# A change to a kernel

A Trainium2 kernel in Tile for eight cores. Each change is traced through the code before it is run; then its result is given, and at the end why.

## The inputs

From the reference program:

~~~python
D_MODEL = 1024
BATCH = 1
SEQ = 256
DEPTH = 2
HEAD_DIM = 64
MOBA_HEADS = 8
MOBA_BLOCK = 256
MOBA_TOPK = 3
SB_HEADS = 8
MLA_HEADS = 8
MLA_Q_LORA = 256
MLA_KV_LORA = 128
MLA_NOPE = 64
MLA_ROPE = 32
MLA_V = 64
MLA_QK = MLA_NOPE + MLA_ROPE
ROPE_THETA = 500000.0
PARTIAL_ROT = HEAD_DIM // 4
Q_BLOCK = 128
D_FF = 2816
N_BRANCH = 3
BRANCH_W = 512
N_SUB = 3
EPS = 1e-6
MOBA_W = MOBA_HEADS * HEAD_DIM
SB_W = SB_HEADS * HEAD_DIM
SPLIT_1 = 3 * MOBA_W
SPLIT_2 = SPLIT_1 + 3 * SB_W
SPLIT_3 = SPLIT_2 + MLA_Q_LORA
SPLIT_4 = SPLIT_3 + MLA_KV_LORA
SPLIT_5 = SPLIT_4 + MLA_ROPE
N_IN = SPLIT_5 + N_BRANCH * D_MODEL
kernel_name = 'hybrid_moba_stickbreak_mla_macaron'
_drawn_inputs = setup_float32
def setup_float32(seed: int = 0) -> dict:
    key = jax.random.key(0)
    ks = jax.random.split(key, 20)
    f32 = jnp.float32
    nrm = lambda k, shape, fan: jax.random.normal(k, shape, f32) * fan ** -0.5
    return {
        'x': jax.random.normal(ks[0], (BATCH, SEQ, D_MODEL), f32),
        'c': jax.random.normal(ks[1], (BATCH, D_MODEL), f32),
        'ada_w': 0.2 * nrm(ks[2], (DEPTH, D_MODEL, N_SUB * 3 * D_MODEL), D_MODEL),
        'ada_b': 0.01 * jax.random.normal(ks[3], (DEPTH, N_SUB * 3 * D_MODEL), f32),
        'norm_pre': 1.0 + 0.05 * jax.random.normal(ks[4], (DEPTH, N_SUB, D_MODEL), f32),
        'norm_post': 1.0 + 0.05 * jax.random.normal(ks[5], (DEPTH, N_SUB, D_MODEL), f32),
        'ffn_w_gate': nrm(ks[6], (DEPTH, 2, D_MODEL, D_FF), D_MODEL),
        'ffn_w_up': nrm(ks[7], (DEPTH, 2, D_MODEL, D_FF), D_MODEL),
        'ffn_w_down': nrm(ks[8], (DEPTH, 2, D_FF, D_MODEL), D_FF),
        'mix_w_in': nrm(ks[9], (DEPTH, D_MODEL, N_IN), D_MODEL),
        'mix_b_gate': 0.1 * jax.random.normal(ks[10], (DEPTH, N_BRANCH, D_MODEL), f32),
        'mla_q_norm': 1.0 + 0.05 * jax.random.normal(ks[11], (DEPTH, MLA_Q_LORA), f32),
        'mla_w_uq': nrm(ks[12], (DEPTH, MLA_Q_LORA, MLA_HEADS * MLA_QK), MLA_Q_LORA),
        'mla_kv_norm': 1.0 + 0.05 * jax.random.normal(ks[13], (DEPTH, MLA_KV_LORA), f32),
        'mla_w_ukv': nrm(ks[14], (DEPTH, MLA_KV_LORA, MLA_HEADS * (MLA_NOPE + MLA_V)), MLA_KV_LORA),
        'mix_w_branch': nrm(ks[15], (DEPTH, N_BRANCH, BRANCH_W, D_MODEL), BRANCH_W),
        'mix_w_out': nrm(ks[16], (DEPTH, D_MODEL, D_MODEL), D_MODEL),
    }
def setup_float32(seed=0):
    import zlib
    import numpy as np
    out = dict(_drawn_inputs(seed))
    spreads = {}
    factors = {'mla_q_norm': 4.768}
    for name, (base, spread) in spreads.items():
        noise = np.random.default_rng([zlib.crc32(name.encode()), seed]).standard_normal(out[name].shape)
        drawn = base * np.exp(spread * noise) if base else spread * noise
        out[name] = __import__('jax').numpy.asarray(drawn.astype(out[name].dtype))
    for name, factor in factors.items():
        out[name] = (out[name] * factor).astype(out[name].dtype)
    return out
def setup_inputs():
    return {k: jnp.asarray(v).astype(jnp.bfloat16) for k, v in setup_float32(0).items()}
~~~

## The kernel

This version passes the check below.

~~~python
import numpy as np
import ml_dtypes
from concourse import mybir
import concourse.bass as bass
from contextlib import ExitStack
BF = mybir.dt.bfloat16
F32 = mybir.dt.float32
I32 = mybir.dt.int32
ALU = mybir.AluOpType
AF = mybir.ActivationFunctionType
AX = mybir.AxisListType
RANKS = ("core_a", "core_b", "hbm")
RG = [list(range(8))]
D = 1024
T = 128
KT = 8
EPS = 1e-6
THETA = 500000.0
GCLAMP = -40.0
NEG = -1e30
WINDOW = 4
def input_shard_spec():
    return {
        "c": (None, RANKS),
        "ada_w": (None, RANKS, None),
        "ffn_w_gate": (None, None, None, RANKS),
        "ffn_w_up": (None, None, None, RANKS),
        "ffn_w_down": (None, None, RANKS, None),
        "mix_b_gate": (None, None, RANKS),
        "mla_w_uq": (None, None, RANKS),
        "mla_w_ukv": (None, None, RANKS),
        "mix_w_branch": (None, None, None, RANKS),
        "mix_w_out": (None, RANKS, None),
    }
def _tables():
    pos = np.arange(256, dtype=np.float32)
    def angles(n):
        inv = np.power(np.float32(THETA), -np.arange(0, n, 2, dtype=np.float32) / np.float32(n))
        return (pos[:, None] * inv[None, :]).astype(np.float32)
    ap, am = angles(16), angles(32)
    cosp = np.concatenate([np.cos(ap), np.cos(ap)], 1).T
    sinp = np.concatenate([-np.sin(ap), np.sin(ap)], 1).T
    cosm = np.concatenate([np.cos(am), np.cos(am)], 1).T
    sinm = np.concatenate([-np.sin(am), np.sin(am)], 1).T
    tab = np.zeros((128, 256), np.float32)
    tab[0:16] = sinp
    tab[32:48] = sinp
    tab[64:96] = cosm
    tab[96:128] = sinm
    return tab, np.ascontiguousarray(cosp.astype(np.float32))
def kernel(tc, ins, outs):
    with tc.manual_schedule():
        _body(tc, ins, outs)
def _body(tc, ins, outs):
    nc = tc.nc
    V, A, P, G, SP = nc.vector, nc.scalar, nc.tensor, nc.gpsimd, nc.sync
    out = outs[0]
    A.preload_act_table_set("natural_log_exp_and_others")
    ii = np.arange(128)
    ident_np = np.eye(128, dtype=np.float32)
    ones_np = np.ones((128, 128), np.float32)
    causal_np = np.where(ii[None, :] <= ii[:, None], 0.0, NEG).astype(np.float32)
    strict_np = np.where(ii[None, :] < ii[:, None], 0.0, NEG).astype(np.float32)
    cst_np = np.concatenate([ident_np, ones_np, causal_np, strict_np], 1).astype(ml_dtypes.bfloat16)
    tab_np, cosp_np = _tables()
    cst_d = nc.inline_tensor(cst_np, name="cst_bf16")
    tab_d = nc.inline_tensor(tab_np, name="rope_tab")
    cosp_d = nc.inline_tensor(cosp_np, name="rope_cosp")
    pid = SP.partition_id()
    with ExitStack() as es:
        one = es.enter_context(tc.tile_pool(name="one", bufs=1))
        wk = es.enter_context(tc.tile_pool(name="wk", bufs=1))
        pp = es.enter_context(tc.tile_pool(name="pp", bufs=8, space=bass.MemoryType.PSUM))
        def ps(shape, dt=F32):
            return pp.tile(shape, dt, name="ps", tag="ps")
        chain = []
        def load(dst, src):
            d = SP.dma_start(out=dst, in_=src)
            chain.append(d)
            if len(chain) > WINDOW:
                tc.add_manual_dep(d.ins, chain[-1 - WINDOW].ins.name,
                                  mybir.DependencyInfo(mybir.DependencyClass.Sync, mybir.DependencyReason.DATA),
                                  reason="bounds the queue that an exchange waits behind")
        c_t = one.tile([128, 1], BF, name="c_t")
        A.dma_start(out=c_t[:], in_=ins["c"][0, :].rearrange("(p o) -> p o", o=1))
        ada = {}
        def load_ada(l, s):
            if s == 0:
                ada[l] = one.tile([128, 9216], BF, name="ada", tag="ada")
            for j in range(s * 4, s * 4 + 4):
                load(ada[l][:, j * 768:(j + 1) * 768], ins["ada_w"][l, :, j * 768:(j + 1) * 768])
        load_ada(0, 0)
        cst = one.tile([128, 4, 128], BF, name="cst")
        A.dma_start(out=cst[:].rearrange("p a b -> p (a b)"), in_=cst_d[:, :])
        ident, ones, causal, strict = (cst[:, i, :] for i in range(4))
        vin = []
        for i in range(2):
            t = one.tile([128, 128], BF, name=f"vin{i}")
            A.dma_start(out=t[0:72, :], in_=ins["ada_b"][i, :].rearrange("(r f) -> r f", f=128))
            src = ins["norm_pre"] if i == 0 else ins["norm_post"]
            A.dma_start(out=t[72:120, :], in_=src[:, :, :].rearrange("l s (k f) -> (l s k) f", f=128))
            vin.append(t)
        A.dma_start(out=vin[0][120:126, :], in_=ins["mix_b_gate"][:, :, :].rearrange("l n f -> (l n) f"))
        A.dma_start(out=vin[1][120:124, :], in_=ins["mla_q_norm"][:, :].rearrange("l (k f) -> (l k) f", f=128))
        A.dma_start(out=vin[1][124:126, :], in_=ins["mla_kv_norm"][:, :])
        xn_in = []
        for h in range(2):
            t = one.tile([128, D], BF, name=f"xin{h}", tag=f"bx{h}")
            load(t[:], ins["x"][0, h * 128:(h + 1) * 128, :])
            xn_in.append(t)
        xo_in = one.tile([32, D], BF, name="xo_in")
        for h in range(2):
            load(xo_in[h * 16:(h + 1) * 16, :], ins["x"][0, bass.ds(pid * 16 + h * 128, 16), :])
        wg, wu, wd = {}, {}, {}
        def load_gu(l, f):
            wg[l, f] = one.tile([128, KT, 352], BF, name="wg", tag=f"wg{(l * 2 + f) % 3}")
            wu[l, f] = one.tile([128, KT, 352], BF, name="wu", tag=f"wu{(l * 2 + f) % 3}")
            for w, nm in ((wg, "ffn_w_gate"), (wu, "ffn_w_up")):
                src = ins[nm][l, f].rearrange("(k p) c -> p k c", p=128)
                for k in range(0, KT, 2):
                    load(w[l, f][:, k:k + 2, :], src[:, k:k + 2, :])
        def load_d(l, f):
            wd[l, f] = one.tile([128, 3, D], BF, name="wd", tag=f"wd{(l * 2 + f) % 3}")
            V.memset(wd[l, f][0:32, 2, :], 0.0)
            for m in range(2):
                load(wd[l, f][:, m, :], ins["ffn_w_down"][l, f, m * 128:(m + 1) * 128, :])
            load(wd[l, f][32:128, 2, :], ins["ffn_w_down"][l, f, 256:352, :])
        wqk, wr, wl, wgt, wb1, wb2, wo, wuq, wukv = ({} for _ in range(9))
        def load_mix(l):
            w_in = ins["mix_w_in"][l].rearrange("(k p) c -> p k c", p=128)
            wuq[l] = one.tile([128, 2, 128], BF, name=f"wuq{l}")
            load(wuq[l][:, :, 0:96], ins["mla_w_uq"][l].rearrange("(k p) c -> p k c", p=128))
            wukv[l] = one.tile([128, 128], BF, name=f"wukv{l}")
            load(wukv[l][:], ins["mla_w_ukv"][l])
            wl[l] = one.tile([128, KT, 416], BF, name=f"wl{l}")
            for k in range(0, KT, 2):
                load(wl[l][:, k:k + 2, :], w_in[:, k:k + 2, 3072:3488])
            wqk[l] = one.tile([128, KT, 3, 2, 64], BF, name=f"wqk{l}")
            for t in range(3):
                for b in range(2):
                    load(wqk[l][:, :, t, b, :], w_in[:, :, bass.ds(pid * 64 + (b * 1536 + t * 512), 64)])
            wgt[l] = one.tile([128, KT, 3, 128], BF, name=f"wgt{l}")
            for n in range(3):
                for k in range(0, KT, 4):
                    load(wgt[l][:, k:k + 4, n, :], w_in[:, k:k + 4, bass.ds(pid * 128 + (3488 + n * 1024), 128)])
            wb1[l] = one.tile([128, 8, 128], BF, name=f"wb1{l}")
            wb2[l] = one.tile([64, 8, 128], BF, name=f"wb2{l}")
            for n in range(2):
                load(wb1[l][n * 64:(n + 1) * 64, :, :], ins["mix_w_branch"][l, n].rearrange("(r p) c -> p r c", p=64))
            load(wb2[l][:], ins["mix_w_branch"][l, 2].rearrange("(r p) c -> p r c", p=64))
            wo[l] = one.tile([128, D], BF, name=f"wo{l}")
            load(wo[l][:], ins["mix_w_out"][l])
        def prep_mix(l):
            wr[l] = one.tile([128, KT, 128], BF, name=f"wr{l}")
            for k in range(2):
                V.tensor_scalar(wuq[l][:, k, 0:96], wuq[l][:, k, 0:96], vec[1][:, 120 + l * 2 + k:121 + l * 2 + k],
                                96.0 ** -0.5, ALU.mult, ALU.mult)
            V.tensor_scalar(wukv[l][:], wukv[l][:], vec[1][:, 124 + l:125 + l], None, ALU.mult)
            V.tensor_copy(wuq[l][:, :, 96:112], wuq[l][:, :, 80:96])
            V.tensor_copy(wuq[l][:, :, 112:128], wuq[l][:, :, 64:80])
            V.tensor_copy(wr[l][:, :, 64:96], wl[l][:, :, 384:416])
            V.tensor_copy(wr[l][:, :, 96:112], wl[l][:, :, 400:416])
            V.tensor_copy(wr[l][:, :, 112:128], wl[l][:, :, 384:400])
            for t in range(2):
                V.memset(wr[l][:, :, t * 32 + 16:t * 32 + 32], 0.0)
                V.tensor_copy(wr[l][:, :, t * 32:t * 32 + 8], wqk[l][:, :, t, 0, 8:16])
                V.tensor_copy(wr[l][:, :, t * 32 + 8:t * 32 + 16], wqk[l][:, :, t, 0, 0:8])
        load_gu(0, 0)
        load_ada(0, 1)
        load_d(0, 0)
        tab = one.tile([128, 256], F32, name="tab")
        load(tab[:], tab_d[:, :])
        cosp = one.tile([16, 256], F32, name="cosp")
        load(cosp[:], cosp_d[:, :])
        load_mix(0)
        load_ada(0, 2)
        load_gu(0, 1)
        load_d(0, 1)
        hrec = [one.tile([128, 8, 128], BF, name=f"hrec{h}") for h in range(2)]
        yrec = [one.tile([128, 8, 128], BF, name=f"yrec{h}") for h in range(2)]
        yg1 = [one.tile([128, 8, T], BF, name=f"yga{h}") for h in range(2)]
        yg2 = [one.tile([64, 8, T], BF, name=f"ygb{h}") for h in range(2)]
        frec = [one.tile([128, D], BF, name=f"frec{h}") for h in range(2)]
        mrec = [one.tile([128, 8, n], F32, name=f"mrec{i}") for i, n in enumerate((24, 24, 24, 72))]
        shared = [t[:] for t in hrec + yrec + yg1 + yg2 + frec + mrec]
        cc = es.enter_context(tc.collective(replica_groups=RG, shared_outs=shared, sems=40))
        sem_i = [0]
        def next_sem():
            sem_i[0] += 1
            return cc.sems[sem_i[0] - 1]
        def send(dst, src, **kw):
            s = next_sem()
            inc = cc.remote_dma_broadcast_einops(dst, src, remote_sem=s, **kw)
            cc.wait_inc(s, inc, acquire=[dst])
        pe = [0.0]
        def mm(o, lhsT, rhs, start=True, stop=True, n=128):
            P.matmul(o, lhsT=lhsT, rhs=rhs, start=start, stop=stop)
            pe[0] += 0.055 if n > 32 else 0.025
        def tr(o, i, idn):
            P.transpose(o, i, idn)
            pe[0] += 0.06
        eps = one.tile([128, 1], F32, name="eps")
        V.memset(eps[:], EPS)
        vec = []
        def sigmoid_exp(dst, src, e):
            A.activation(e, src, AF.Exp, scale=-1.0)
            A.activation(e, e, AF.Ln, bias=1.0)
            A.activation(dst, e, AF.Exp, scale=-1.0)
        cact = one.tile([128, 1], BF, name="cact")
        cc0 = one.tile([128, 1], F32, name="cc0")
        V.tensor_scalar(cc0[:], c_t[:], GCLAMP, None, ALU.max)
        ce = one.tile([128, 1], F32, name="ce")
        csg = one.tile([128, 1], F32, name="csg")
        sigmoid_exp(csg[:], cc0[:], ce[:])
        V.tensor_tensor(cact[:], csg[:], c_t[:], ALU.mult)
        bgate = one.tile([128, 6], F32, name="bgate")
        def vectors():
            for i in range(2):
                pt = ps([128, 128], BF)
                tr(pt[:, 0:126], vin[i][0:126, :], ident[0:126, 0:126])
                t = one.tile([128, 126], F32, name=f"vec{i}")
                V.tensor_copy(t[:], pt[:, 0:126])
                vec.append(t)
            V.tensor_copy(bgate[:], vec[0][:, 120:126])
            for l in range(2):
                for s in (0, 2):
                    o = 72 + (l * 3 + s) * 8
                    V.tensor_scalar(vec[1][:, o:o + 8], vec[1][:, o:o + 8], 0.5, None, ALU.mult)
        mod = [one.tile([128, 72], F32, name=f"mod{l}") for l in range(2)]
        Sx = [one.tile([128, 24], F32, name=f"Sx{l}") for l in range(2)]
        Gx = [one.tile([128, 24], F32, name=f"Gx{l}") for l in range(2)]
        def ada_mm(i, l, j0, j1):
            n = j1 - j0
            pm = ps([128, 512])
            for j in range(n):
                mm(pm[:, j:j + 1], ada[l][:, (j0 + j) * 128:(j0 + j + 1) * 128], cact[:])
            ms = one.tile([128, n], F32, name=f"ms{i}")
            V.tensor_copy(ms[:], pm[:, 0:n])
            send(mrec[i][:], ms[:], repeat="R p f -> S p R f")
        def ada_fin(i, l, j0, j1):
            V.tensor_reduce(mod[l][:, j0:j1], mrec[i][:].rearrange("p r j -> p j r"), AX.X, ALU.add)
            V.tensor_tensor(mod[l][:, j0:j1], mod[l][:, j0:j1], vec[l][:, j0:j1], ALU.add)
            for s in range(j0 // 24, j1 // 24):
                o = 72 + (l * 3 + s) * 8
                V.scalar_tensor_tensor(Sx[l][:, s * 8:s * 8 + 8], mod[l][:, s * 24 + 8:s * 24 + 16], 1.0,
                                       vec[0][:, o:o + 8], ALU.add, ALU.mult)
                V.scalar_tensor_tensor(Gx[l][:, s * 8:s * 8 + 8], mod[l][:, s * 24 + 16:s * 24 + 24], 1.0,
                                       vec[1][:, o:o + 8], ALU.add, ALU.mult)
        def rsqrt(dst, src, scale):
            A.activation(dst, src, AF.Ln, scale=scale, bias=eps[:])
            A.activation(dst, dst, AF.Exp, scale=-0.5)
        x_own = [one.tile([128, KT, 16], F32, name=f"x_own{h}") for h in range(2)]
        h0 = [None, None]
        def first_h():
            ss = wk.tile([128, 2], F32, name="ss0")
            r = wk.tile([128, 2], F32, name="ss1")
            pt = []
            for h in range(2):
                junk = wk.tile([128, D], BF, name="junk", tag=f"ysrc{h}")
                A.activation(junk[:], xn_in[h][:], AF.Square, accum_out=ss[:, h:h + 1])
            rsqrt(r[:], ss[:], 1.0 / D)
            for h in range(2):
                xs = xn_in[h]
                V.tensor_scalar(xs[:], xs[:], r[:, h:h + 1], None, ALU.mult)
                p = [ps([128, 4, 128], BF), ps([128, 4, 128], BF)]
                for k in range(KT):
                    tr(p[k % 2][:, k // 2, :], xs[:, k * 128:(k + 1) * 128], ident)
                pt.append(p)
            po = ps([128, KT, 32], BF)
            for k in range(KT):
                tr(po[:, k, :], xo_in[:, k * 128:(k + 1) * 128], ident[0:32, 0:32])
            for h in range(2):
                V.tensor_copy(x_own[h][:], po[:, :, h * 16:(h + 1) * 16])
            ada_fin(0, 0, 0, 24)
            for h in range(2):
                ht = one.tile([128, KT, T], BF, name=f"h0{h}", tag=f"h0{h}")
                for k in range(KT):
                    sc, sh = Sx[0][:, k:k + 1], mod[0][:, k:k + 1]
                    if k % 2:
                        A.activation(ht[:, k, :], pt[h][1][:, k // 2, :], AF.Identity, bias=sh, scale=sc)
                    else:
                        V.tensor_scalar(ht[:, k, :], pt[h][0][:, k // 2, :], sc, sh, ALU.mult, ALU.add)
                h0[h] = lambda k, ht=ht: ht[:, k, :]
        def send_partial(h, py):
            ysrc = wk.tile([128, 8, KT, 16], BF, name="ysrc", tag=f"ysrc{h}")
            for i in range(2):
                o = ysrc[:, :, i * 4:(i + 1) * 4, :].rearrange("p s k t -> p k s t")
                s = py[i][:].rearrange("p k (s t) -> p k s t", t=16)
                if i:
                    A.activation(o, s, AF.Copy)
                else:
                    V.tensor_copy(o, s)
            send(yrec[h][:], ysrc[:].rearrange("p s k t -> p s (k t)"), rearrange="R p S f -> S p R f")
        def ffn(h, l, f, hk):
            cols = (0, 128, 224)
            gc = wk.tile([128, 3, T], F32, name="gc", tag=f"gc{h}")
            sg = wk.tile([128, 3, T], F32, name="sg", tag=f"sg{h}")
            a = wk.tile([128, 3, T], BF, name="act", tag=f"act{h}")
            for m in range(3):
                pg = ps([128, T])
                for k in range(KT):
                    mm(pg[:], wg[l, f][:, k, cols[m]:cols[m] + 128], hk(k), k == 0, k == KT - 1)
                V.tensor_scalar(gc[:, m, :], pg[:], GCLAMP, None, ALU.max)
                sigmoid_exp(sg[:, m, :], gc[:, m, :], sg[:, m, :])
                yield 0.0
            for m in range(3):
                V.tensor_tensor(sg[:, m, :], gc[:, m, :], sg[:, m, :], ALU.mult)
                pu = ps([128, T])
                for k in range(KT):
                    mm(pu[:], wu[l, f][:, k, cols[m]:cols[m] + 128], hk(k), k == 0, k == KT - 1)
                V.tensor_tensor(a[:, m, :], sg[:, m, :], pu[:], ALU.mult)
                yield 0.0 if m < 2 else 0.5
            py = [ps([128, 4, T]), ps([128, 4, T])]
            for kd in range(KT):
                for m in range(3):
                    mm(py[kd // 4][:, kd % 4, :], wd[l, f][:, m, kd * 128:(kd + 1) * 128], a[:, m, :], m == 0, m == 2)
            send_partial(h, py)
        def sumsq(dst, sq):
            for k in range(KT):
                mm(dst, ones, sq[:, k, :], k == 0, k == KT - 1, n=16)
        def bc_t(vecap):
            return vecap.unsqueeze(2).to_broadcast([128, KT, 16])
        def bc_k(vecap):
            return vecap.unsqueeze(1).to_broadcast([128, KT, 16])
        def norm(h, l, s, last):
            yield 2.7
            py = ps([128, KT, 16])
            for r in range(8):
                mm(py[:].rearrange("p k t -> p (k t)"), ident, yrec[h][:, r, :], r == 0, r == 7)
            sq = wk.tile([128, KT, 16], BF, name="sq", tag=f"sq{h}")
            A.activation(sq[:], py[:], AF.Square)
            yg = wk.tile([128, KT, 16], F32, name="yg", tag=f"yg{h}")
            V.tensor_tensor(yg[:], py[:], bc_t(Gx[l][:, s * 8:s * 8 + 8]), ALU.mult)
            yield 0.5
            pq = ps([128, 16])
            sumsq(pq[:], sq)
            r = wk.tile([128, 16], F32, name="rn", tag=f"rn{h}")
            rsqrt(r[:], pq[:], 1.0 / D)
            V.tensor_tensor(yg[:], yg[:], bc_k(r[:]), ALU.mult)
            x = x_own[h]
            if last:
                xo = wk.tile([128, KT, 16], BF, name="xo", tag=f"sq{h}")
                V.tensor_tensor(xo[:], x[:], yg[:], ALU.add)
                yield 0.9
                pt = ps([16, KT, 128], BF)
                for k in range(KT):
                    tr(pt[:, k, :], xo[:, k, :], ident)
                fs = wk.tile([16, KT, 128], BF, name="fs", tag=f"ysrc{h}")
                V.tensor_copy(fs[:, 0:4, :], pt[:, 0:4, :])
                A.activation(fs[:, 4:8, :], pt[:, 4:8, :], AF.Copy)
                send(frec[h][:], fs[:].rearrange("p k f -> p (k f)"), repeat="R t f -> S (R t) f")
                SP.dma_start(out=out[0, h * 128:(h + 1) * 128, :], in_=frec[h][:])
                return None
            V.tensor_tensor(x[:], x[:], yg[:], ALU.add)
            l2, s2 = (l, s + 1) if s < 2 else (l + 1, 0)
            sq = wk.tile([128, KT, 16], BF, name="sq", tag=f"sq{h}")
            A.activation(sq[:], x[:], AF.Square)
            xs = wk.tile([128, KT, 16], F32, name="xsm", tag=f"xsm{h}")
            V.tensor_tensor(xs[:], x[:], bc_t(Sx[l2][:, s2 * 8:s2 * 8 + 8]), ALU.mult)
            yield 1.7
            pq = ps([128, 16])
            sumsq(pq[:], sq)
            r = wk.tile([128, 16], F32, name="rn", tag=f"rn{h}")
            rsqrt(r[:], pq[:], 1.0 / D)
            V.tensor_tensor(xs[:], xs[:], bc_k(r[:]), ALU.mult)
            hs = wk.tile([128, KT, 16], BF, name="hs", tag=f"hs{h}")
            V.tensor_tensor(hs[:], xs[:], bc_t(mod[l2][:, s2 * 24:s2 * 24 + 8]), ALU.add)
            send(hrec[h][:], hs[:].rearrange("p k t -> p (k t)"), repeat="R p f -> S p R f")
            yield 2.9
            return lambda k: hrec[h][:, :, k * 16:(k + 1) * 16]
        kT, kM, vN, vM = {}, {}, {}, {}
        gth = {}
        def mix1(h, l, hk):
            tok = slice(h * 128, (h + 1) * 128)
            def w1(shape, dt, nm):
                return wk.tile(shape, dt, name=nm, tag=f"{nm}_{h}")
            if h == 0:
                prep_mix(l)
            pk, pl = ps([128, T]), ps([128, 2, T])
            for i, o in ((2, pk[:]), (0, pl[:, 0, :]), (1, pl[:, 1, :])):
                for k in range(KT):
                    mm(o, wl[l][:, k, i * 128:(i + 1) * 128], hk(k), k == 0, k == KT - 1)
                if i == 2:
                    csk = w1([128, T], BF, "csk")
                    A.activation(csk[:], pk[:], AF.Square)
                yield 0.0
            csq = w1([128, 2, T], BF, "csq")
            A.activation(csq[:], pl[:], AF.Square)
            craw = w1([128, 2, T], BF, "craw")
            V.tensor_copy(craw[:], pl[:])
            pn = ps([128, T])
            mm(pn[:], ones, csk[:])
            rkv = w1([128, T], F32, "rkv")
            rsqrt(rkv[:], pn[:], 1.0 / 128)
            ckv = w1([128, T], BF, "ckv")
            V.tensor_tensor(ckv[:], rkv[:], pk[:], ALU.mult)
            pa = ps([128, 2, T])
            qk = w1([128, 2, T], BF, f"qk{l}")
            for t in range(2):
                for k in range(KT):
                    mm(pa[:, t, :], wqk[l][:, k, t, :, :].rearrange("p b c -> p (b c)"), hk(k), k == 0, k == KT - 1)
                yield 0.0
            A.activation(qk[:], pa[:], AF.Copy)
            kT[l, h] = qk
            cs = w1([16, 2, T], F32, "cs")
            V.tensor_tensor(cs[:], pa[0:16, :, :], cosp[:, tok].unsqueeze(1).to_broadcast([16, 2, T]), ALU.mult)
            pq = ps([128, T])
            for i in range(2):
                mm(pq[:], wuq[l][:, i, :], craw[:, i, :], i == 0, i == 1)
            ps1 = ps([128, 1])
            for i in range(2):
                mm(ps1[:], csq[:, i, :], ones[:, 0:1], i == 0, i == 1, n=1)
            rq = w1([128, 1], F32, "rq")
            rsqrt(rq[:], ps1[:], 1.0 / 256)
            qM = w1([96, T], BF, "qM")
            rqt = w1([128, T], F32, "rqt")
            V.tensor_tensor(rqt[64:128, :], pq[64:128, :], tab[64:128, tok], ALU.mult)
            A.activation(qM[0:64, :], pq[0:64, :], AF.Copy)
            V.tensor_tensor(qM[64:96, :], rqt[64:96, :], rqt[96:128, :], ALU.add)
            pr = ps([128, T])
            for k in range(KT):
                mm(pr[:], wr[l][:, k, :], hk(k), k == 0, k == KT - 1)
            pkv = ps([128, 2, T])
            mm(pkv[0:64, 0, :], wukv[l][:, 0:64], ckv[:])
            mm(pkv[:, 1, 0:64], ckv[:], wukv[l][:, 64:128])
            rt = w1([128, T], F32, "rt")
            V.tensor_tensor(rt[:], pr[:], tab[:, tok], ALU.mult)
            kM[l, h] = w1([96, T], BF, "kM")
            A.activation(kM[l, h][0:64, :], pkv[0:64, 0, :], AF.Copy)
            for t in range(2):
                V.tensor_tensor(qk[0:16, t, :], cs[:, t, :], rt[t * 32:t * 32 + 16, :], ALU.add)
            V.tensor_tensor(kM[l, h][64:96, :], rt[64:96, :], rt[96:128, :], ALU.add)
            vM[l, h] = w1([128, 64], BF, "vM")
            V.tensor_copy(vM[l, h][:], pkv[:, 1, 0:64])
            yield 0.0
            pv = ps([128, T])
            for k in range(KT):
                mm(pv[:], wqk[l][:, k, 2, :, :].rearrange("p b c -> p (b c)"), hk(k), k == 0, k == KT - 1)
            vT = w1([128, T], BF, "vT")
            A.activation(vT[:], pv[:], AF.Copy)
            yield 0.0
            while h and (l, 0) not in vN:
                yield 0.1
            nk = h + 1
            nkeys = nk * 128
            def scores(q, kk, msk):
                p = ps([128, 256])
                for j in range(nk):
                    lastj = j == nk - 1
                    mm(p[:, j * 128:(j + 1) * 128], q, kk[j], True, not lastj)
                    if lastj:
                        mm(p[:, j * 128:(j + 1) * 128], ident, msk, False, True)
                return p
            def softmax_a(nm, p, scale):
                mx = w1([128, 1], F32, nm + "mx")
                V.reduce_max(mx[:], p[:, 0:nkeys], AX.X)
                V.tensor_scalar(mx[:], mx[:], scale, -1.0, ALU.mult, ALU.mult)
                e = w1([128, 256], BF, nm + "e")
                sm = w1([128, 1], F32, nm + "sm")
                A.activation(e[:, 0:nkeys], p[:, 0:nkeys], AF.Exp, bias=mx[:], scale=scale, accum_out=sm[:])
                return e, sm
            def softmax_b(nm, e, sm):
                V.reciprocal(sm[:], sm[:])
                V.tensor_scalar(e[:, 0:nkeys], e[:, 0:nkeys], sm[:], None, ALU.mult)
                return e
            pB = scores(qk[64:128, 0, :], [kT[l, j][64:128, 1, :] for j in range(nk)], strict)
            zc = w1([128, 256], F32, "zc")
            V.tensor_scalar(zc[:, 0:nkeys], pB[:, 0:nkeys], -GCLAMP / 0.125, None, ALU.min)
            pA = scores(qk[0:64, 0, :], [kT[l, j][0:64, 1, :] for j in range(nk)], causal)
            A.activation(zc[:, 0:nkeys], zc[:, 0:nkeys], AF.Exp, scale=0.125)
            A.activation(zc[:, 0:nkeys], zc[:, 0:nkeys], AF.Ln, bias=1.0)
            A.activation(zc[:, 0:nkeys], zc[:, 0:nkeys], AF.Exp, scale=-1.0)
            eA, smA = softmax_a("sa", pA, 0.125)
            pt = ps([128, 128], BF)
            tr(pt[:], vT[:], ident)
            pC = scores(qM[0:96, :], [kM[l, j][0:96, :] for j in range(nk)], causal)
            vN[l, h] = w1([128, 128], BF, "vN")
            cp = w1([128, 257], F32, "cp")
            V.memset(cp[:, nkeys:nkeys + 1], 1.0)
            rev = zc[:, 0:nkeys][:, ::-1]
            V.tensor_copy(vN[l, h][:], pt[:])
            eC, smC = softmax_a("sc", pC, rq[:])
            V.tensor_tensor_scan(cp[:, 0:nkeys][:, ::-1], rev, rev, 1.0, ALU.mult, ALU.bypass)
            wB = w1([128, 256], BF, "wB")
            V.tensor_tensor(wB[:, 0:nkeys], cp[:, 1:nkeys + 1], cp[:, 0:nkeys], ALU.subtract)
            wA = softmax_b("sa", eA, smA)
            wC = softmax_b("sc", eC, smC)
            yield 0.0
            gt = wk.tile([128, 3, T], F32, name="gt", tag=f"gt{h}")
            gth[h] = gt
            for n in range(3):
                pg = ps([128, T])
                for k in range(KT):
                    mm(pg[:], wgt[l][:, k, n, :], hk(k), k == 0, k == KT - 1)
                V.tensor_scalar(gt[:, n, :], pg[:], bgate[:, l * 3 + n:l * 3 + n + 1], GCLAMP, ALU.add, ALU.max)
                yield 0.0
            y1, y2 = w1([128, T], BF, "y1"), w1([64, T], BF, "y2")
            br = ((wB, [vN[l, j][:, 64:128] for j in range(nk)], y1[64:128, :]),
                  (wA, [vN[l, j][:, 0:64] for j in range(nk)], y1[0:64, :]),
                  (wC, [vM[l, j][:] for j in range(nk)], y2[:]))
            wt = []
            for i, (w, vs, dst) in enumerate(br):
                pt = ps([128, 2, 128], BF)
                for j in range(nk):
                    tr(pt[:, j, :], w[:, j * 128:(j + 1) * 128], ident)
                t = w1([128, 2, 128], BF, f"wt{i}")
                if i == 1:
                    A.activation(t[:, 0:nk, :], pt[:, 0:nk, :], AF.Copy)
                else:
                    V.tensor_copy(t[:, 0:nk, :], pt[:, 0:nk, :])
                wt.append(t)
            yield 0.2
            for i, (w, vs, dst) in enumerate(br):
                po = ps([128, T])
                po_ = po[64:128, :] if i == 0 else po[0:64, :]
                for j in range(nk):
                    mm(po_, vs[j], wt[i][:, j, :], j == 0, j == nk - 1)
                if i == 1:
                    A.activation(dst, po_, AF.Copy)
                else:
                    V.tensor_copy(dst, po_)
                if i == 1:
                    send(yg1[h][:], y1[:], repeat="R p f -> S p R f")
            send(yg2[h][:], y2[:], repeat="R p f -> S p R f")
            sigmoid_exp(gt[:], gt[:], gt[:])
            yield 2.7
        def mix2(h, l):
            m3 = wk.tile([128, 3, T], F32, name="m3", tag=f"gc{h}")
            gt = gth[h]
            for n in range(3):
                o = ps([128, T])[:]
                for r in range(8):
                    if n < 2:
                        lo = slice(n * 64, (n + 1) * 64)
                        mm(o, wb1[l][lo, r, :], yg1[h][lo, r, :], r == 0, r == 7)
                    else:
                        mm(o, wb2[l][:, r, :], yg2[h][:, r, :], r == 0, r == 7)
                V.tensor_tensor(m3[:, n, :], gt[:, n, :], o, ALU.mult)
                if n == 1:
                    V.tensor_tensor(m3[:, 0, :], m3[:, 0, :], m3[:, 1, :], ALU.add)
                yield 0.0 if n < 2 else 0.8
            mg = wk.tile([128, T], BF, name="mg", tag=f"mg{h}")
            V.tensor_tensor(mg[:], m3[:, 0, :], m3[:, 2, :], ALU.add)
            py = [ps([128, 4, T]), ps([128, 4, T])]
            for kd in range(KT):
                mm(py[kd // 4][:, kd % 4, :], wo[l][:, kd * 128:(kd + 1) * 128], mg[:])
            send_partial(h, py)
        def stream(h):
            hk = h0[h]
            for l in range(2):
                if l:
                    hk = yield from norm(h, 0, 2, False)
                yield from ffn(h, l, 0, hk)
                if l == 0:
                    if h == 0:
                        ada_mm(1, 0, 24, 48)
                        yield 1.0
                    else:
                        ada_fin(1, 0, 24, 48)
                hk = yield from norm(h, l, 0, False)
                if l == 0 and h == 0:
                    ada_mm(2, 0, 48, 72)
                    load_ada(1, 0)
                    load_ada(1, 1)
                    load_ada(1, 2)
                    load_gu(1, 0)
                    load_d(1, 0)
                    load_mix(1)
                    yield 0.7
                yield from mix1(h, l, hk)
                if l == 0 and h == 1:
                    ada_fin(2, 0, 48, 72)
                    load_gu(1, 1)
                    load_d(1, 1)
                yield from mix2(h, l)
                hk = yield from norm(h, l, 1, False)
                yield from ffn(h, l, 1, hk)
                if l == 0:
                    if h == 0:
                        ada_mm(3, 1, 0, 72)
                        yield 0.0
                    else:
                        ada_fin(3, 1, 0, 72)
            yield from norm(h, 1, 2, True)
        vectors()
        ada_mm(0, 0, 0, 24)
        first_h()
        t_pe = 0.0
        run = {0: (0.0, stream(0)), 1: (0.5, stream(1))}
        while run:
            i = min(run, key=lambda j: (max(run[j][0], t_pe), run[j][0], j))
            ready, g = run[i]
            pe[0] = 0.0
            try:
                dt = next(g)
            except StopIteration:
                del run[i]
                continue
            t_pe = max(t_pe, ready) + pe[0]
            run[i] = (t_pe + dt, g)
~~~

## The check

Each version is built for the chip and then run in the instruction-level simulator with its race detector on. The run must end, and the outputs must be finite and agree with the reference within bounds. A version can fail by a data race, a semaphore race, a deadlock, NaN or inf, wrong values, a read of memory that it has not written, or a refusal by the build. The simulator fills memory that was never written with NaN and refuses most reads of bytes that still belong to an earlier tile. Tile gives a tile its slot at its first write; tiles of one tag take their slots in the order in which the code first writes them, while other ready work may be reordered; a deadlock over slots is found when the kernel is built.

## Change 1, to the kernel above

~~~diff
--- before.py
+++ after.py
@@ -18,7 +18,6 @@
 THETA = 500000.0
 GCLAMP = -40.0
 NEG = -1e30
-WINDOW = 4
 def input_shard_spec():
     return {
         "c": (None, RANKS),
@@ -73,12 +72,12 @@
         pp = es.enter_context(tc.tile_pool(name="pp", bufs=8, space=bass.MemoryType.PSUM))
         def ps(shape, dt=F32):
             return pp.tile(shape, dt, name="ps", tag="ps")
-        chain = []
+        chain, window = [], [6]
         def load(dst, src):
             d = SP.dma_start(out=dst, in_=src)
             chain.append(d)
-            if len(chain) > WINDOW:
-                tc.add_manual_dep(d.ins, chain[-1 - WINDOW].ins.name,
+            if len(chain) > window[0]:
+                tc.add_manual_dep(d.ins, chain[-1 - window[0]].ins.name,
                                   mybir.DependencyInfo(mybir.DependencyClass.Sync, mybir.DependencyReason.DATA),
                                   reason="bounds the queue that an exchange waits behind")
         c_t = one.tile([128, 1], BF, name="c_t")
@@ -96,13 +95,13 @@
         vin = []
         for i in range(2):
             t = one.tile([128, 128], BF, name=f"vin{i}")
-            A.dma_start(out=t[0:72, :], in_=ins["ada_b"][i, :].rearrange("(r f) -> r f", f=128))
+            G.dma_start(out=t[0:72, :], in_=ins["ada_b"][i, :].rearrange("(r f) -> r f", f=128))
             src = ins["norm_pre"] if i == 0 else ins["norm_post"]
-            A.dma_start(out=t[72:120, :], in_=src[:, :, :].rearrange("l s (k f) -> (l s k) f", f=128))
+            G.dma_start(out=t[72:120, :], in_=src[:, :, :].rearrange("l s (k f) -> (l s k) f", f=128))
             vin.append(t)
-        A.dma_start(out=vin[0][120:126, :], in_=ins["mix_b_gate"][:, :, :].rearrange("l n f -> (l n) f"))
-        A.dma_start(out=vin[1][120:124, :], in_=ins["mla_q_norm"][:, :].rearrange("l (k f) -> (l k) f", f=128))
-        A.dma_start(out=vin[1][124:126, :], in_=ins["mla_kv_norm"][:, :])
+        G.dma_start(out=vin[0][120:126, :], in_=ins["mix_b_gate"][:, :, :].rearrange("l n f -> (l n) f"))
+        G.dma_start(out=vin[1][120:124, :], in_=ins["mla_q_norm"][:, :].rearrange("l (k f) -> (l k) f", f=128))
+        G.dma_start(out=vin[1][124:126, :], in_=ins["mla_kv_norm"][:, :])
         xn_in = []
         for h in range(2):
             t = one.tile([128, D], BF, name=f"xin{h}", tag=f"bx{h}")
@@ -139,6 +138,7 @@
             for t in range(3):
                 for b in range(2):
                     load(wqk[l][:, :, t, b, :], w_in[:, :, bass.ds(pid * 64 + (b * 1536 + t * 512), 64)])
+            window[0] = 3
             wgt[l] = one.tile([128, KT, 3, 128], BF, name=f"wgt{l}")
             for n in range(3):
                 for k in range(0, KT, 4):
@@ -172,6 +172,7 @@
         load(tab[:], tab_d[:, :])
         cosp = one.tile([16, 256], F32, name="cosp")
         load(cosp[:], cosp_d[:, :])
+        window[0] = 4
         load_mix(0)
         load_ada(0, 2)
         load_gu(0, 1)
@@ -558,6 +559,7 @@
                     else:
                         ada_fin(1, 0, 24, 48)
                 hk = yield from norm(h, l, 0, False)
+                yield from mix1(h, l, hk)
                 if l == 0 and h == 0:
                     ada_mm(2, 0, 48, 72)
                     load_ada(1, 0)
@@ -566,8 +568,7 @@
                     load_gu(1, 0)
                     load_d(1, 0)
                     load_mix(1)
-                    yield 0.7
-                yield from mix1(h, l, hk)
+                    yield 1.4
                 if l == 0 and h == 1:
                     ada_fin(2, 0, 48, 72)
                     load_gu(1, 1)
@@ -588,7 +589,7 @@
         t_pe = 0.0
         run = {0: (0.0, stream(0)), 1: (0.5, stream(1))}
         while run:
-            i = min(run, key=lambda j: (max(run[j][0], t_pe), run[j][0], j))
+            i = min(run, key=lambda j: (max(run[j][0], t_pe), j))
             ready, g = run[i]
             pe[0] = 0.0
             try:
~~~

### Trace

1. The diff, hunk by hunk.
 - `WINDOW` is removed and becomes `window = [6]`, later 4 before `load_mix(0)` and 3 inside `load_mix`. It sets which earlier load each SP load depends on.
 - Seven loads of `vin` move from `A.dma_start` to `G.dma_start`.
 - In `stream`, `mix1` moves ahead of the `ada_mm(2,...)` block, and `yield 0.7` becomes `yield 1.4`. This touches `mrec[2]`, the `ada` tag and the layer 1 weight tiles.
 - The selection key drops `run[j][0]`, so two ready streams tie and stream 0 always wins. This alters the order in which all instructions are written.

2. Window. Is `chain[-1 - window[0]]` ever out of range? The guard is `len(chain) > window[0]`. With 6, the seventh load has length 7 and uses index -7, which is the first load. A later drop to 4 or 3 only picks a nearer, earlier load. Every edge points backwards, so no cycle arises. `window` is a list, so the assignment inside `load_mix` is legal. Closed.

3. GpSimd DMAs. These are plain bf16 to bf16 copies from DRAM to SBUF with no transpose. The Trainium skill's DMA page allows plain DMAs from GpSimd through the software generator. Their consumer is `tr(pt[:, 0:126], vin[i][0:126, :], ...)`, whose dependencies Tile tracks. Rows 0-71, 72-119 and 120-125 are all still written. Closed.

4. The order of writing depends on the simulated clock, and the streams share data that one of them produces: `ada_fin(1)`, `ada_fin(2)` and `ada_fin(3)` are all called by stream 1 only. Does stream 0 now reach a read of `Sx` or `Gx` before stream 1 has written it? The loop is run by hand, with 0.055 per ordinary mm, 0.025 for n=16 and 0.06 per transpose. Call the six gate and up chunks of `ffn` F1-F6 (0.44 each) and the down projection F7 (1.32). Call the three computing chunks of `norm` N1 (0.44), N2 and N3 (0.2 each).

5. First ffn. Stream 0 wins every tie: F1-F6 end at 2.64, ready 3.14. Stream 1 runs F1 (3.08) and F2 (3.52). Stream 0 runs F7 and `ada_mm(1)`: 3.52 + 1.32 + 1.32 = 6.16, ready 7.16. Stream 1 runs F3, F4, F5 to 7.48. Stream 0 enters `norm` and yields 2.7, ready 10.18. Stream 1 runs F6 (7.92, ready 8.42), then F7 to 9.74 and `ada_fin(1)`, ready 12.44. Stream 0 runs N1 at 10.18 and N2 at 11.12, where it reads `Sx[0][8:16]`. The write came first, so this place holds.

6. First mix1. Stream 0 runs N3 at 13.02, ready 16.12; stream 1 runs N1-N3 and is ready at 18.38. Stream 0 runs `mix1` from 16.12: 0.44 three times, 0.495, 0.44, 0.71, 0.44, 0.39, three gates, 0.18, reaching 21.415, ready 21.615. Stream 1 runs one chunk to 21.855; stream 0 ends its products at 22.02, ready 24.72. Stream 1 runs on to 24.985, and stream 0 runs `ada_mm(2)` to 26.305, ready 27.705.

7. Is `ada_fin(2)` after that send, and before stream 0's next reads? Stream 1 runs scores and two gates to 27.74. Stream 0 runs three chunks of `mix2` to 29.06, ready 29.86. Stream 1 reaches 29.86, ready 30.06. Stream 0 sends its partial at 30.30 and `norm` makes it ready at 33.00. Stream 1 ends its products at 30.63, ready 33.33. Stream 0 runs N1 to 33.44, ready 33.94. Stream 1 then runs `ada_fin(2)` and two `mix2` chunks to 34.32. Only now does stream 0 run N2 and read `Sx[0][16:24]`. The order survives here, by about 0.6.

8. Second ffn of layer 0. Stream 0's N2 ends at 34.52, its N3 at 36.42, ready 39.32. Stream 1 ends `mix2` at 36.20, ready 38.90, and its N1 runs to 39.34, ready 39.84. Stream 0 starts F1 at 39.34 and, holding every tie, runs F1-F6 to 41.98, ready 42.48. Stream 1, ready since 39.84, gets N2 only at 41.98, ending at 42.18, ready 43.88. Stream 0 then runs F7 and `ada_mm(3, 1, 0, 72)` in one step: 42.48 + 1.32 + 3.96 = 47.76, with `yield 0.0`. Stream 0 wins that tie too and enters `norm(h, 0, 2, False)`, whose `yield 2.7` makes it ready at 50.46.

9. Stream 1 gets N3 at 47.76, ending at 47.96, and `yield 2.9` makes it ready at 50.86. Stream 0 runs N1 at 50.46 to 50.90, ready 51.40. Stream 1 runs F1 (51.34) and F2 (51.78). Both are ready, so stream 0 runs N2. In it, `l2, s2 = (l, s + 1) if s < 2 else (l + 1, 0)` gives (1, 0), and `V.tensor_tensor(xs[:], x[:], bc_t(Sx[l2][:, s2 * 8:s2 * 8 + 8]), ALU.mult)` reads `Sx[1][:, 0:8]`.

10. Who has written `Sx[1]`? Only `ada_fin(3, 1, 0, 72)`, which stream 1 calls after its own F7. Stream 1 still owes F3-F7. There is no earlier writer: `Sx = [one.tile([128, 24], F32, ...)]` has no memset. Tile tracks a dependency on writes already issued, so the read has nothing to wait for, and VectorE's queue is strict FIFO. The later N3 reads `mod[1]`. The margin is several chunks, so small slips in the sums would not restore it.

11. Did the older key avoid this? With ready time as the second field, stream 1's N2 enters soon after 39.84, its N3 before the large `ada_mm(3)` step, and it is ready before 47.76. It then runs F1-F6 during stream 0's 2.7 wait, and F7 with `ada_fin(3)` precedes N2. The counts are consistent with a passing version.

12. Remaining places, briefly. PSUM: `mix1` holds at most `pk`, `pl`, `pa` across yields, and the other stream's chunks consume what they open, so eight banks suffice if slots come from a free pool. Tag `ada`: `load_ada(1, 0)` still follows the last reader, `ada_mm(2)`. Semaphores: 4 + 2 × 16 = 36 sends against 40, unchanged. `load_mix(1)` still precedes `prep_mix(1)`.

13. Weighing. The window, queue and `mix1` moves hold. The new tie rule puts the read of `Sx[1]` ahead of its only writer on every schedule, because the order of writing is fixed at build. The likeliest first report is a read of a tile that was never written; NaN in the result would be the consequence, ranked second, and a refusal at build third.

Verdict before the run: it reads memory that it has not written, or goes out of bounds (chance of passing: 5 in 100).

### Result

The version read memory that it had not written, or went out of bounds.

~~~text
concourse.bass_interp.WorkerFailure: Worker process crashed during simulation: 1 (exit code 1), 2 (exit code 1), 3 (exit code 1), 4 (exit code 1), 5 (exit code 1), 6 (exit code 1), 7 (exit code 1), 8 (exit code 1)
Worker 1 raised RuntimeError: Attempt to read data for sbuf tensor Sx1_237 (id: 53) accessed memory that's uninitialized
(The other workers' errors are in this exception's `raised`, and on stderr.)
~~~

## Trying a fix

Steps 8 to 10 already found it: `Sx1_237` in the message is the `Sx[1]` that step 10 names, read before its only writer. A repair can hold stream 0 until `ada_fin` has written that part. A guard in `norm` does so for every part and keeps the tie rule.

~~~diff
--- before.py
+++ after.py
@@ -231,4 +231,5 @@
         Sx = [one.tile([128, 24], F32, name=f"Sx{l}") for l in range(2)]
         Gx = [one.tile([128, 24], F32, name=f"Gx{l}") for l in range(2)]
+        fin = set()
         def ada_mm(i, l, j0, j1):
             n = j1 - j0
@@ -243,4 +244,5 @@
             V.tensor_tensor(mod[l][:, j0:j1], mod[l][:, j0:j1], vec[l][:, j0:j1], ALU.add)
             for s in range(j0 // 24, j1 // 24):
+                fin.add((l, s))
                 o = 72 + (l * 3 + s) * 8
                 V.scalar_tensor_tensor(Sx[l][:, s * 8:s * 8 + 8], mod[l][:, s * 24 + 8:s * 24 + 16], 1.0,
@@ -355,4 +357,6 @@
             V.tensor_tensor(x[:], x[:], yg[:], ALU.add)
             l2, s2 = (l, s + 1) if s < 2 else (l + 1, 0)
+            while (l2, s2) not in fin:
+                yield 0.1
             sq = wk.tile([128, KT, 16], BF, name="sq", tag=f"sq{h}")
             A.activation(sq[:], x[:], AF.Square)
~~~

Stream 0 cannot write its read of `Sx`, `mod` or the later `Gx` until `ada_fin` is written; the 0.6 margin of step 7 no longer matters. Each `yield 0.1` lets stream 1 go on. At the three guarded places stream 1 needs nothing more from stream 0, and no PSUM tile is held. The new interleaving of layer 1 is the remaining risk, for slots or for stream 1 passing `prep_mix(1)`; it appears small. Chance of passing: 88 in 100.

The patched version passed the check.

The pass confirms that, with the guard, each read of `Sx` and `mod` in `norm` is traced after its `ada_fin`; the patched version was not run on a chip. This cures the fault. It keeps the tie rule but lets stream 0 stand back at the guard, giving up its lead there. The same wait could stand in `stream` before `norm(h, 0, 2, False)`, holding the first norm chunk too. No run tested the other hunks alone.

## Why change 1 failed

The rule is Tile's: it orders a read after writes already traced, so a writer traced later gives no dependency. Before the change the ready time in the selection key let the longer-waiting stream go first, which put the writer ahead. A chip would be harmed too: VectorE's queue is strict FIFO by the Trainium skill, and the write comes later in that queue, so the multiply would use whatever bytes lay there.

The trace in hindsight. The forecast was right, by the true cause, and steps 8 to 10 decided it. Recounted, the times 39.34, 41.98, 47.76, 50.46, 51.40 and 51.78 hold, as do the 36 sends.

Step 11 rests on an estimate: it carries times from the changed order into the older key, without replaying the older kernel, where `mix1` also stood elsewhere. The unchanged kernel's pass supports its conclusion but not its individual times.

The failing run settles which tile is met first. The patched version's pass supports step 12's conclusions on PSUM, tags and semaphores beyond that read, in the simulator and for its own interleaving. The trace named no second fault, and none showed.

To carry over. When a change alters the rule that interleaves generators, replay its clock and check that each tile which one stream writes and another reads is written first in traced order, since Tile adds no dependency on a write not yet traced.
